# Split float32r down projection for half of each expert chunk, tail buffers placed in the weight slots, and the key/value columns of w_in loaded from the Scalar queue

A Trainium2 kernel in raw Bass, reviewed for correctness before it was run.

## The reference

~~~python
import jax, jax.numpy as jnp
from jax import lax
import numpy as np
D_MODEL = 1024
BATCH = 1
SEQ = 1024
DEPTH = 1
GRID_W = 64
CTX_LEN = 256
HEAD_DIM = 64
N_Q_HEADS = 12
N_KV_HEADS = 4
Q_PER_KV = N_Q_HEADS // N_KV_HEADS
ATTN_WIDTH = N_Q_HEADS * HEAD_DIM
KV_WIDTH = N_KV_HEADS * HEAD_DIM
N_FOURIER_GROUPS = 4
FOURIER_GROUP_DIM = 64
FOURIER_WIDTH = N_FOURIER_GROUPS * FOURIER_GROUP_DIM
MIX_WIDTH = FOURIER_WIDTH + ATTN_WIDTH
IN_WIDTH = FOURIER_WIDTH + ATTN_WIDTH + 2 * KV_WIDTH
Q_BLOCK = 128
ROPE_BASE = 10000.0
N_EXPERTS = 16
EC_CAPACITY_FACTOR = 2
D_EXPERT = 2048
N_MOD = 6
NORM_EPS = 1e-6
kernel_name = "hymba_fnet_gqa_ec_moe_dit"
def rms_norm(x, g):
    xf = x.astype(jnp.float32)
    y = xf * lax.rsqrt(jnp.mean(xf * xf, axis=-1, keepdims=True) + NORM_EPS)
    return (y * g.astype(jnp.float32)).astype(x.dtype)
def modulate(x, g, shift, scale):
    return rms_norm(x, g) * (1 + scale) + shift
def split_projection(p):
    f = p[..., :FOURIER_WIDTH]
    q = p[..., FOURIER_WIDTH:FOURIER_WIDTH + ATTN_WIDTH]
    k = p[..., FOURIER_WIDTH + ATTN_WIDTH:FOURIER_WIDTH + ATTN_WIDTH + KV_WIDTH]
    v = p[..., FOURIER_WIDTH + ATTN_WIDTH + KV_WIDTH:]
    return f, q, k, v
def fourier_mix(f, w_four):
    B, N = f.shape[:2]
    fg = f.reshape(B, N, N_FOURIER_GROUPS, FOURIER_GROUP_DIM).astype(jnp.float32)
    y = jnp.fft.fftn(fg, axes=(1, 3), norm="ortho").real.astype(f.dtype)
    y = jnp.einsum('bngc,gcd->bngd', y, w_four)
    return y.reshape(B, N, FOURIER_WIDTH)
def rope_1d(x, pos):
    half = x.shape[-1] // 2
    freqs = ROPE_BASE ** (-jnp.arange(half, dtype=jnp.float32) / half)
    ang = pos.astype(jnp.float32)[:, None] * freqs[None, :]
    cos = jnp.cos(ang)[None, :, None, :]
    sin = jnp.sin(ang)[None, :, None, :]
    x1 = x[..., :half].astype(jnp.float32)
    x2 = x[..., half:].astype(jnp.float32)
    return jnp.concatenate([x1 * cos - x2 * sin, x1 * sin + x2 * cos], axis=-1).astype(x.dtype)
def axial_rope(x, row, col):
    h = HEAD_DIM // 2
    return jnp.concatenate([rope_1d(x[..., :h], row), rope_1d(x[..., h:], col)], axis=-1)
def heads(t, n_heads, g):
    B, N = t.shape[:2]
    return rms_norm(t.reshape(B, N, n_heads, HEAD_DIM), g)
def gqa_block(qi, k_all, v_all):
    s = jnp.einsum('bqkgd,bskd->bkgqs', qi, k_all).astype(jnp.float32) * (HEAD_DIM ** -0.5)
    p = jax.nn.softmax(s, axis=-1).astype(v_all.dtype)
    return jnp.einsum('bkgqs,bskd->bqkgd', p, v_all)
def latent_attention(q, k_lat, v_lat, k_ctx, v_ctx):
    B, N = q.shape[:2]
    k_all = jnp.concatenate([k_lat, k_ctx], axis=1)
    v_all = jnp.concatenate([v_lat, v_ctx], axis=1)
    nb = N // Q_BLOCK
    qb = q.reshape(B, nb, Q_BLOCK, N_KV_HEADS, Q_PER_KV, HEAD_DIM).swapaxes(0, 1)
    o = lax.map(lambda qi: gqa_block(qi, k_all, v_all), qb)
    return o.swapaxes(0, 1).reshape(B, N, ATTN_WIDTH)
def context_attention(q, k, v):
    B, L = q.shape[:2]
    qg = q.reshape(B, L, N_KV_HEADS, Q_PER_KV, HEAD_DIM)
    return gqa_block(qg, k, v).reshape(B, L, ATTN_WIDTH)
def expert_choice_ffn(h, w_router, w_gate, w_up, w_down):
    B, N, D = h.shape
    cap = EC_CAPACITY_FACTOR * N // N_EXPERTS
    aff = jax.nn.softmax(jnp.einsum('bnd,de->bne', h, w_router).astype(jnp.float32), axis=-1)
    gates, idx = lax.top_k(aff.swapaxes(1, 2), cap)
    bidx = jnp.arange(B)[:, None, None]
    xe = h[bidx, idx]
    hid = jax.nn.silu(jnp.einsum('becd,edf->becf', xe, w_gate)) * jnp.einsum('becd,edf->becf', xe, w_up)
    ye = jnp.einsum('becf,efd->becd', hid, w_down) * gates[..., None].astype(h.dtype)
    return jnp.zeros_like(h).at[bidx, idx].add(ye)
def setup_inputs(seed: int = 0) -> dict:
    key = jax.random.key(seed)
    ks = jax.random.split(key, 20)
    f32 = jnp.float32
    nrm = lambda k, shp, s: jax.random.normal(k, shp, f32) * s
    return {
        "x": nrm(ks[0], (BATCH, SEQ, D_MODEL), 1.0),
        "c": nrm(ks[1], (BATCH, D_MODEL), 1.0),
        "ctx": nrm(ks[2], (BATCH, CTX_LEN, D_MODEL), 1.0),
        "c_ctx": nrm(ks[3], (D_MODEL,), 1.0),
        "w_mod": nrm(ks[4], (DEPTH, D_MODEL, N_MOD * D_MODEL), 0.5 * D_MODEL ** -0.5),
        "b_mod": nrm(ks[5], (DEPTH, N_MOD * D_MODEL), 0.02),
        "norm_mix_g": 1.0 + nrm(ks[6], (DEPTH, D_MODEL), 0.1),
        "norm_ffn_g": 1.0 + nrm(ks[7], (DEPTH, D_MODEL), 0.1),
        "w_in": nrm(ks[8], (DEPTH, D_MODEL, IN_WIDTH), D_MODEL ** -0.5),
        "w_four": nrm(ks[9], (DEPTH, N_FOURIER_GROUPS, FOURIER_GROUP_DIM, FOURIER_GROUP_DIM), FOURIER_GROUP_DIM ** -0.5),
        "q_norm_g": 1.0 + nrm(ks[10], (DEPTH, HEAD_DIM), 0.1),
        "k_norm_g": 1.0 + nrm(ks[11], (DEPTH, HEAD_DIM), 0.1),
        "w_out": nrm(ks[12], (DEPTH, MIX_WIDTH, D_MODEL), MIX_WIDTH ** -0.5),
        "w_router": nrm(ks[13], (DEPTH, D_MODEL, N_EXPERTS), D_MODEL ** -0.5),
        "w_gate": nrm(ks[14], (DEPTH, N_EXPERTS, D_MODEL, D_EXPERT), D_MODEL ** -0.5),
        "w_up": nrm(ks[15], (DEPTH, N_EXPERTS, D_MODEL, D_EXPERT), D_MODEL ** -0.5),
        "w_down": nrm(ks[16], (DEPTH, N_EXPERTS, D_EXPERT, D_MODEL), D_EXPERT ** -0.5),
        "final_norm_g": 1.0 + nrm(ks[17], (D_MODEL,), 0.1),
    }
def reference(x, c, ctx, c_ctx, w_mod, b_mod, norm_mix_g, norm_ffn_g, w_in, w_four,
              q_norm_g, k_norm_g, w_out, w_router, w_gate, w_up, w_down, final_norm_g):
    B, N, _ = x.shape
    rows = N // GRID_W
    row = jnp.repeat(jnp.arange(rows, dtype=jnp.int32), GRID_W)
    col = jnp.tile(jnp.arange(GRID_W, dtype=jnp.int32), rows)
    for l in range(DEPTH):
        last = l == DEPTH - 1
        mod_x = (jax.nn.silu(c) @ w_mod[l] + b_mod[l])[:, None, :]
        mod_c = (jax.nn.silu(c_ctx) @ w_mod[l] + b_mod[l])[None, None, :]
        sh1, sc1, g1, sh2, sc2, g2 = jnp.split(mod_x, N_MOD, axis=-1)
        csh1, csc1, cg1, csh2, csc2, cg2 = jnp.split(mod_c, N_MOD, axis=-1)
        hx = modulate(x, norm_mix_g[l], sh1, sc1)
        hc = modulate(ctx, norm_mix_g[l], csh1, csc1)
        fx, qx, kx, vx = split_projection(hx @ w_in[l])
        fc, qc, kc, vc = split_projection(hc @ w_in[l])
        qx = axial_rope(heads(qx, N_Q_HEADS, q_norm_g[l]), row, col)
        kx = axial_rope(heads(kx, N_KV_HEADS, k_norm_g[l]), row, col)
        vx = vx.reshape(B, N, N_KV_HEADS, HEAD_DIM)
        kc = heads(kc, N_KV_HEADS, k_norm_g[l])
        vc = vc.reshape(B, ctx.shape[1], N_KV_HEADS, HEAD_DIM)
        attn_x = latent_attention(qx, kx, vx, kc, vc)
        four_x = fourier_mix(fx, w_four[l])
        x = x + g1 * (jnp.concatenate([four_x, attn_x], axis=-1) @ w_out[l])
        x = x + g2 * expert_choice_ffn(modulate(x, norm_ffn_g[l], sh2, sc2),
                                       w_router[l], w_gate[l], w_up[l], w_down[l])
        if not last:
            qc = heads(qc, N_Q_HEADS, q_norm_g[l])
            attn_c = context_attention(qc, kc, vc)
            four_c = fourier_mix(fc, w_four[l])
            ctx = ctx + cg1 * (jnp.concatenate([four_c, attn_c], axis=-1) @ w_out[l])
            ctx = ctx + cg2 * expert_choice_ffn(modulate(ctx, norm_ffn_g[l], csh2, csc2),
                                                w_router[l], w_gate[l], w_up[l], w_down[l])
    return rms_norm(x, final_norm_g)
_drawn_inputs = setup_inputs
def setup_inputs(seed=0):
    import zlib
    import numpy as np
    out = dict(_drawn_inputs(seed))
    spreads = {}
    factors = {'ctx': 8.0,
     'c_ctx': 3.504,
     'b_mod': 4.156,
     'norm_mix_g': 4.409,
     'norm_ffn_g': 3.05,
     'q_norm_g': 8.0,
     'k_norm_g': 8.0}
    for name, (base, spread) in spreads.items():
        noise = np.random.default_rng([zlib.crc32(name.encode()), seed]).standard_normal(out[name].shape)
        drawn = base * np.exp(spread * noise) if base else spread * noise
        out[name] = __import__('jax').numpy.asarray(drawn.astype(out[name].dtype))
    for name, factor in factors.items():
        out[name] = (out[name] * factor).astype(out[name].dtype)
    return out
~~~

## The kernel before

This version passed the check below.

Parts that the change does not touch are left out, as marked.

~~~python
from contextlib import ExitStack
import numpy as np
import concourse.bass as bass
from concourse import mybir
P = 128
D = 1024
N = 1024
L = 256
HD = 64
NQ, NKV = 12, 4
REP = NQ // NKV
FG, FD = 4, 64
FW = FG * FD
QW, KW = NQ * HD, NKV * HD
IN = FW + QW + 2 * KW
QK = QW + KW
NH = NQ + NKV
E = 16
DE = 2048
CAP = 2 * N // E
GRID = 64
EPS = 1e-6
ROOT = float(D) ** 0.5
KD = D // P
TL, TC = N // P, L // P
TS = TL + TC
KEYS = N + L
HALF = N // 2 + 1
UC = 512
UM = 256
SCALE = HD ** -0.5 * HD
# ... lines 32 to 34 left out
ALU = mybir.AluOpType
ACT = mybir.ActivationFunctionType
AX = mybir.AxisListType.X
INPUTS = ["x", "c", "ctx", "c_ctx", "w_mod", "b_mod", "norm_mix_g", "norm_ffn_g", "w_in", "w_four",
# ... lines 39 to 56 left out
def build(nc, a, out):
    ctx = ExitStack()
    def dram(name, shape, dt):
        return nc.dram_tensor(name, shape, dt, kind="Internal").ap()
    def sem(name):
        return ctx.enter_context(nc.semaphore(name))
    def sb(name, shape, dt=F32, where=ctx):
        return where.enter_context(nc.sbuf_tensor(name, shape, dt))
# ... lines 65 to 77 left out
    with ctx:
        psum = ctx.enter_context(nc.psum_tensor("banks", [P, 8, 512], F32))
# ... lines 80 to 85 left out
        K = ExitStack()
# ... lines 87 to 90 left out
        A = ExitStack()
# ... lines 92 to 109 left out
        rot = sq
        c_wide = xt[:, :].rearrange("p (k n) -> p k n", n=P)
        hlq = sb("hlq", [P, NQ, 2, 2, HD], F32R, A)
        hlk = sb("hlk", [P, NKV, 2, HD], F32R, A)
        qst = sb("qst", [P, NQ, 2, P], F32, A)
        c_rows = qst[0:2, :, :, :].rearrange("p h a n -> p (h a n)")
        row_unit = [unit[i][:, :, :] for i in range(2)] + [win[:, :, i * UM:(i + 1) * UM] for i in range(6)]
        s = {n: sem(n) for n in (
            "ident_done", "f_done", "small_in", "tables_in", "vec_t", "silu_done", "wide_done", "c_row_done", "c_col_done", "cols_done",
            "win_in", "x_in", "ss_done", "rstd_done", "xn_done", "xT_done", "hTa", "hTb", "proj_done",
            "prj_done", "pool_qk", "ss16_done", "rstd16_done", "hl_done", "pool_v", "v_done", "qkt_done",
            "qkt_act", "qkt_dve", "q_out", "row_mm", "row_done", "unit_used", "norm_row_in",
            "mean_done", "dve_order", "pool_order", "eps_done")}
        unit_in = [sem(f"unit_in{i}") for i in range(2)]
        row_in = [sem(f"row_in{i}") for i in range(8)]
        NC_UNITS, NR_UNITS = 2 * D // UM, 4 * D // UM
        def pipeline(eng, stages):
            def step(s_, par):
                for stage, ahead in stages:
# ... lines 129 to 143 left out
        XT, PJ, QT = 0, 2, 5
        ROW_BANKS = (0, 1, 7, 2, 3, 4)
        EARLY = 5
        QTG = 7
        with nc.Block() as block:
            @block.sync
            def _(sp):
                for r, v in ((0, a["c"].rearrange("b (k p) -> (b k) p", p=P)), (KD, a["c_ctx"].rearrange("(k p) -> k p", p=P)),
                             (2 * KD, a["b_mod"][0][0:2 * D].rearrange("(k p) -> k p", p=P)),
                             (4 * KD, a["norm_mix_g"][0].rearrange("(k p) -> k p", p=P))):
                    sp.dma_start(vec[r:r + v.shape[0], :], v).then_inc(s["small_in"], 16)
                sp.dma_start(xt[:, :], ctx_d[0]).then_inc(s["x_in"], 16)
                for u in range(NC_UNITS):
                    if u >= 2:
                        sp.wait_ge(s["unit_used"], u - 1)
                    sp.dma_start(unit[u % 2][:, :, :], w_mod[:, :, u * UM:(u + 1) * UM]).then_inc(unit_in[u % 2], 16)
                for c in (2, 1, 0):
                    sp.dma_start(win[:, :, c * 512:(c + 1) * 512], w_in[:, :, c * 512:(c + 1) * 512]).then_inc(s["win_in"], 16)
                    if c == 2:
                        sp.dma_start(g_qk[:, 0, :], row(a["q_norm_g"][0])).then_inc(s["tables_in"], 16)
                        sp.dma_start(g_qk[:, 1, :], row(a["k_norm_g"][0])).then_inc(s["tables_in"], 16)
                        sp.dma_start(rope[:, :, :, :], a["rope"].rearrange("a (t p) d -> p a t d", p=P)).then_inc(s["q_out"], 16)
                def mod_unit(u):
                    sp.dma_start(row_unit[u % 8], w_mod[:, :, (NC_UNITS + u) * UM:(NC_UNITS + u + 1) * UM]).then_inc(row_in[u % 8], 16)
                def prep(n, par, kind):
                    if isinstance(n, int) and n == 0:
                        return
                    src = ctx_d[n] if kind == "ctx" else x_d[n - TC]
                    sp.wait_ge(s["xn_done"], n)
                    sp.dma_start(xt[:, :], src).then_inc(s["x_in"], 16)
                    if isinstance(n, int) and n == TC + 1:
                        sp.dma_start(rows[:, :, :].rearrange("p a d -> p (a d)"), row(a["b_mod"][0][2 * D:6 * D])).then_inc(s["norm_row_in"], 16)
# ... lines 176 to 178 left out
                def three(n, par, kind):
# ... lines 180 to 184 left out
                    if isinstance(n, int) and n == TS - 2:
                        sp.wait_ge(s["proj_done"], TS)
                        for u in range(2, 8):
                            mod_unit(u)
                        sp.wait_ge(s["xT_done"], 2 * TS)
                        sp.dma_start(xn[:, :], row(a["norm_ffn_g"][0])).then_inc(s["norm_row_in"], 16)
                pipeline(sp, ((prep, 2), (three, -2)))
                for u in range(8, NR_UNITS):
                    sp.wait_ge(s["row_mm"], u - 7)
                    mod_unit(u)
                sp.wait_ge(s["q_out"], 16 * (TL + 1))
            @block.gpsimd
            def _(pool):
# ... lines 198 to 207 left out
                def prep(n, par, kind):
                    pool.wait_ge(s["ss_done"], n + 1)
                    after(pool, s["xn_done"], n)
                    pool.tensor_tensor(stat[:, 1:2], stat[:, 0:1], eps_c[:, 1:2], ALU.add).then_inc(s["mean_done"], 1)
                    pool.wait_ge(s["mean_done"], n + 1)
                    pool.tensor_tensor(stat[:, 2:3], stat[:, 1:2], eps_c[:, 0:1], ALU.pow).then_inc(s["rstd_done"], 1)
                def norm(n, par, kind):
                    c0 = 0 if kind == "lat" else QW
# ... lines 216 to 218 left out
                    pool.tensor_tensor(sq[:, c0:QK], prj[:, FW + c0:FW + QK], prj[:, FW + c0:FW + QK], ALU.mult).then_inc(s["pool_qk"], 1)
                    pool.tensor_copy(vs[:, n, :, 0, :], prj[:, FW + QK:IN].rearrange("p (h d) -> p h d", d=HD)).then_inc(s["pool_v"], 1)
                    if kind == "lat":
                        pool.tensor_copy(f_tok[:, n - TC, :], prj[:, 0:FW]).then_inc(s["f_done"], 1)
                    pool.wait_ge(s["ss16_done"], n + 1)
                    after(pool, s["hl_done"], n)
                    pool.tensor_tensor(ss[:, 1, h0:NH], ss[:, 0, h0:NH], ss[:, 3, h0:NH], ALU.add).then_inc(s["eps_done"], 1)
                    pool.wait_ge(s["eps_done"], n + 2)
                    pool.tensor_tensor(ss[:, 0, h0:NH], ss[:, 1, h0:NH], ss[:, 2, h0:NH], ALU.pow).then_inc(s["rstd16_done"], 1)
                pipeline(pool, ((norm, -1), (prep, 2)))
            @block.scalar
            def _(act):
                act.wait_ge(s["vec_t"], 1)
                act.activation(c_sig[:, :, :].rearrange("p k j -> p j k"),
                               psum[:, 6, 0:2 * KD].rearrange("p (j k) -> p j k", k=KD), ACT.Silu).then_inc(s["silu_done"], 1)
                for u in range(NC_UNITS):
                    act.wait_ge(s["unit_used"], u + 1)
                    act.activation(c_rows[:, u * UM:(u + 1) * UM], psum[0:2, u % 2, 0:UM], ACT.Copy).then_inc(s["c_row_done"], 1)
                def prep(n, par, kind):
                    act.wait_ge(s["x_in"], 16 * (n + 1))
                    after(act, s["rstd_done"], n)
                    act.activation(junk[:, :], xt[:, :], ACT.Square, accum_out=stat[:, 0:1]).then_inc(s["ss_done"], 1)
                def turn(n, par, kind):
                    act.wait_ge(s["xT_done"], 2 * n + 1)
                    after(act, s["proj_done"], n - 1)
                    if isinstance(n, int) and n == 0:
                        act.wait_ge(s["cols_done"], 2)
                    j = 1 if kind == "ctx" else 0
                    for k in range(KD // 2):
                        i = act.activation(ht[par][:, k, :], psum[:, XT, k * P:(k + 1) * P], ACT.Identity,
                                           scale=mod_col[:, 0, j, k:k + 1], bias=mod_col[:, 1, j, k:k + 1])
                    i.then_inc(s["hTa"], 1)
                def two(n, par, kind):
                    act.wait_ge(s["proj_done"], n + 1)
                    c0 = 0 if kind == "lat" else FW + QW
                    after(act, s["pool_v"], n)
# ... lines 255 to 257 left out
                    pj = psum[:, PJ:PJ + 3, :].rearrange("p a n -> p (a n)")
                    act.activation(prj[:, c0:IN], pj[:, c0:IN], ACT.Copy).then_inc(s["prj_done"], 1)
                def three(n, par, kind):
                    base = (n - TC) * QTG + TC
                    if kind == "ctx":
                        act.wait_ge(s["qkt_done"], n + 1)
                        act.activation(ks[:, 0:2, bass.ds(n * P, P)],
                                       psum[:, QT, 0:2 * P].rearrange("p (h n) -> p h n", n=P), ACT.Copy).then_inc(s["qkt_act"], 4)
                        return
                    act.wait_ge(s["q_out"], (n - TC + 1) * 16)
                    for j in range(0, QTG, 2):
                        act.wait_ge(s["qkt_done"], base + j + 1)
                        src = psum[:, QT, :].rearrange("p (h n) -> p h n", n=P)
                        dst = ks[:, :, bass.ds(n * P, P)] if j == 0 else \
                            qst[:, 2 * (j - 1):2 * j, :, :].rearrange("p h a n -> p (h a) n")
                        act.activation(dst, src, ACT.Copy).then_inc(s["qkt_act"], 1)
                pipeline(act, ((three, -2), (turn, 1), (prep, 2), (two, 0)))
            @block.vector
            def _(dve):
# ... lines 277 to 293 left out
                CH = {"lat": 5, "ctx": 2}
                def prep(n, par, kind):
                    dve.wait_ge(s["rstd_done"], n + 1)
                    after(dve, s["xT_done"], 2 * n)
                    dve.tensor_scalar(xn[:, :], xt[:, :], stat[:, 2:3], ROOT, ALU.mult, ALU.mult).then_inc(s["xn_done"], 1)
                def turn(n, par, kind):
                    dve.wait_ge(s["xT_done"], 2 * n + 2)
                    after(dve, s["proj_done"], n - 1)
                    j = 1 if kind == "ctx" else 0
                    for k in range(KD // 2, KD):
                        i = dve.tensor_scalar(ht[par][:, k, :], psum[:, XT + 1, (k - KD // 2) * P:(k - KD // 2 + 1) * P],
                                              mod_col[:, 0, j, k:k + 1], mod_col[:, 1, j, k:k + 1], ALU.mult, ALU.add)
                    i.then_inc(s["hTb"], 1)
                def norm(n, par, kind):
                    if isinstance(n, int) and n == 0:
                        dve.wait_ge(s["tables_in"], 16 * 2)
                        dve.wait_ge(s["q_out"], 16)
                    if isinstance(n, int) and n == TS - 2:
                        dve.wait_ge(s["xn_done"], TS)
                        dve.tensor_copy(c_wide, c_sig[:, :, 0:1].broadcast_to([P, KD, P])).then_inc(s["wide_done"], 1)
                    c0 = 0 if kind == "lat" else QW
# ... lines 315 to 362 left out
                    if kind == "lat":
                        dve.tensor_tensor(hlq[:, :, 1, :, :], vq, hlq[:, :, 0, :, :].bitcast(F32), ALU.subtract)
                    dve.tensor_tensor(hlk[:, :, 1, :], hv(v[:, QW:QK]), hlk[:, :, 0, :].bitcast(F32), ALU.subtract).then_inc(s["hl_done"], 1)
                    assert count[0] == CH[kind]
                def three(n, par, kind):
# ... lines 368 to 392 left out
            def _(pe):
# ... lines 394 to 397 left out
                for u in range(NC_UNITS):
                    pe.wait_ge(unit_in[u % 2], 16 * (u // 2 + 1))
                    if u >= 2:
                        pe.wait_ge(s["c_row_done"], u - 1)
# ... lines 402 to 409 left out
                def turn(n, par, kind):
                    pe.wait_ge(s["xn_done"], n + 1)
                    after(pe, s["hTa"], n)
                    after(pe, s["hTb"], n)
                    for k in range(KD):
                        i = pe.transpose(psum[:, XT + k // 4, (k % 4) * P:(k % 4 + 1) * P], xn[:, k * P:(k + 1) * P], ident[:, :])
                        if k % 4 == 3:
                            i.then_inc(s["xT_done"], 1)
                def two(n, par, kind):
                    pe.wait_ge(s["hTa"], n + 1)
                    pe.wait_ge(s["hTb"], n + 1)
                    if isinstance(n, int) and n in (0, TC):
                        pe.wait_ge(s["win_in"], 16 if n == 0 else 48)
                    after(pe, s["prj_done"], n)
                    for c in ((1, 0, 2) if kind == "lat" else (2,)):
                        for k in range(KD):
                            i = pe.matmul(psum[:, PJ + c, :], ht[par][:, k, :], win[:, k, c * 512:(c + 1) * 512],
                                          start=(k == 0), stop=(k == KD - 1))
                    i.then_inc(s["proj_done"], 1)
                def mod_row(u):
                    if u == 0:
                        pe.wait_ge(s["wide_done"], 1)
                        pe.wait_ge(s["hTa"], TS)
                        pe.wait_ge(s["hTb"], TS)
                    if u == 3:
                        pe.wait_ge(s["prj_done"], TS)
# ... lines 436 to 476 left out
def nc_phase_b(nc, ctx, sem, sb, a, K, psum, ident, ones, rows, aff, eps_c, ks, vs, f_tok, y_t,
               q_d, h2_d, acc_d, x_d):
    G1, SH2, SC2, G2 = range(4)
    F = ExitStack()
# ... lines 481 to 486 left out
    with nc.Block() as block:
# ... lines 488 to 512 left out
        def _(act):
            for c in range(2):
                for i in range(2):
                    act.wait_ge(s["g_mm"], 2 * c + i + 1)
                    act.activation(gt[:, c, i, 0:HALF - 1], psum[:, 2 * c + i, :], ACT.Copy).then_inc(s["g_done"], 1)
            for c in range(2):
                act.wait_ge(s["y_mm"], 3 * c + 1)
                act.activation(y_t[:, c, 0:HALF - 1], psum[:, 2 * c, :], ACT.Copy).then_inc(s["y_done"], 1)
        @block.tensor
        def _(pe):
# ... lines 523 to 539 left out
            for c in range(2):
                for (bank, lo, hi, b) in ((2 * c, 0, 512, 1), (2 * c + 1, 1, 512, 2), (7, 512, 513, 1)):
                    o = psum[:, bank, 0:hi - lo] if bank < 7 else psum[:, 7, c:c + 1]
                    pe.matmul(o, ab[:, c, 0, :], gt[:, c, 0, lo:hi], start=True, stop=False)
                    pe.matmul(o, ab[:, c, b, :], gt[:, c, 1, lo:hi], start=False, stop=True).then_inc(s["y_mm"], 1)
    F.close()
    B = ExitStack()
# ... lines 547 to 574 left out
    CH = [(0, 512), (512, 1024), (1024, KEYS)]
    NCH = len(CH)
    NS = NCH * NQ
    KT = TS
    NT = KT * NKV
    PTB, OB, MB = 4, 6, 7
# ... lines 581 to 614 left out
    with nc.Block() as block:
# ... lines 616 to 667 left out
        def _(act):
            def step(t, prev, cur):
                use = use_numbers(prev, cur)
                fl = flushes(prev, cur)
                for i in range(NQ):
                    its = items(i, prev, cur)
                    ex = behind(t, i, prev, cur)
                    for c in range(NCH + 1):
# ... lines 676 to 685 left out
                        if c == 0 and i in fl:
                            G = 4 * t + fl[i]
# ... lines 688 to 710 left out
                    if prev and i == 6:
                        act.wait_ge(s["x2_done"], 2 * t)
                        after(act, s["rstd_done"], t - 1)
                        act.activation(junk2[:, :], x2[:, :], ACT.Square, accum_out=st2[:, 0:1]).then_inc(s["ss_done"], 1)
                    if prev and i == 10:
                        act.wait_ge(s["neg_done"], t)
                        act.activation(lg[:, 1, :], psum[:, MB, 0:E], ACT.Exp, bias=st2[:, 3:4], scale=1.0,
                                       accum_out=lg[:, 2, 0:1]).then_inc(s["lexp"], 1)
                    if prev and i == 11:
                        act.wait_ge(s["misc_mm"], misc(t, use["AF"]) + 1)
                        act.activation(aff[:, bass.ds((t - 1) * P, P)], psum[0:E, MB, 0:P], ACT.Copy).then_inc(s["misc_free"], 1)
            schedule(step, act)
        @block.vector
        def _(dve):
            def step(t, prev, cur):
# ... lines 726 to 734 left out
                for i in range(NQ):
                    its = items(i, prev, cur)
                    for c in range(NCH + 1):
# ... lines 738 to 745 left out
                        if c < len(its):
                            k = its[c]
                            dve.wait_ge(s["hi_done"], NT * t + k + 1)
                            dve.tensor_tensor(ptl[:, k % 4, :], psum[:, PTB + k % 2, 0:REP * P], pth[:, k % 4, :].bitcast(F32),
                                              ALU.subtract).then_inc(s["lo_done"], 1)
                        if c == 0 and i in fl:
                            G = 4 * t + fl[i]
# ... lines 753 to 770 left out
                    if prev and i in (4, 5):
# ... lines 772 to 774 left out
                        if j == 0:
                            dve.wait_ge(s["x_in"], 16 * t)
                            after(dve, s["x2_out"], 16 * (t - 1))
                            after(dve, s["h2a"], t - 1)
# ... lines 779 to 781 left out
                    if prev and i == 7:
                        dve.wait_ge(s["rstd_done"], t)
                        after(dve, s["h2_out"], 16 * (t - 1))
                        dve.scalar_tensor_tensor(out=h2[:, :], in0=x2[:, :], scalar=st2[:, 2:3], in1=rows[:, SC2, :],
# ... lines 786 to 798 left out
        def _(pe):
            def step(t, prev, cur):
                use = use_numbers(prev, cur)
                fl = flushes(prev, cur)
                def times(k):
                    n = NT * t + k
                    g, kt = k // KT, k % KT
                    pe.wait_ge(s["lo_done"], n + 1)
                    if kt == 0:
                        after(pe, s["osum_done"], 4 * t + g)
# ... lines 809 to 814 left out
                for i in range(NQ):
                    its = items(i, prev, cur)
                    for c in range(NCH + 1):
                        if cur and c < NCH:
# ... lines 819 to 825 left out
                            pe.matmul(o, qt[:, i, 0, :], ks[:, i // 3, lo:hi], start=True, stop=False)
                            pe.matmul(o, qt[:, i, 1, :], ks[:, i // 3, lo:hi], start=False, stop=True).then_inc(s["s_done"], 1)
                        if c == 0 and i in fl:
                            k0 = KT * (fl[i] + 1)
                            times(k0 - 2)
                            times(k0 - 1)
                            G = 4 * t + fl[i]
# ... lines 833 to 836 left out
                        if c < len(its):
# ... lines 838 to 842 left out
                            if not (isinstance(t, int) and t == 0 and k < 2):
                                pe.wait_ge(s["lo_done"], n - 1)
                            for r in range(REP):
                                ins = pe.transpose(psum[:, PTB + k % 2, r * P:(r + 1) * P],
# ... lines 847 to 850 left out
                    if prev and i in (4, 5):
                        j = i - 4
                        if isinstance(t, int) and t == 1 and j == 0:
                            pe.wait_ge(s["w_in"], 16 * 6)
                        pe.wait_ge(s["mix_done"], 4 * t)
                        pe.wait_ge(s["ymix_done"], t)
# ... lines 857 to 878 left out
def nc_phase_m(nc, ctx, sem, sb, a, psum, ident, rows, aff, eps_c, h2_d, acc_d, w_gate, w_up, w_down, out_d):
    G1, SH2, SC2, G2 = range(4)
    M = ExitStack()
    NU = 4
    CH = KD * UC // 2
    NJ = DE // UC
# ... lines 885 to 889 left out
    gcol = sb("gcol", [P, E], F32, M)
    idx_g = sb("idx_g", [P, 1], U32, M)
    idx_s = sb("idx_s", [P, 1], U32, M)
    gate_s = sb("gate_s", [P, 1], F32, M)
    xe = sb("xe", [P, D], F32, M)
    x_hi, x_lo = (sb(f"x_{n}", [P, KD, P], F32R, M) for n in ("hi", "lo"))
    w_hi, w_lo = ([[sb(f"w_{n}{i}{c}", [P, CH], F32R, M) for c in range(2)] for i in range(2)] for n in ("hi", "lo"))
    sil = [sb(f"sil{i}", [P, UC], F32, M) for i in range(2)]
    hid = [sb(f"hid{i}", [P, UC], F32, M) for i in range(2)]
    hidt = [sb(f"hidt{i}", [P, UC // P, P], F32, M) for i in range(2)]
    ysc = sb("ysc", [P, D], F32, M)
    carry = sb("carry", [P, 2], F32, M)
    fgain = sb("fgain", [P, D], F32, M)
    xa = [sb(f"xa{i}", [P, D], F32, M) for i in range(4)]
    sqj = sb("sqj", [P, D], F32, M)
    fst = sb("fst", [P, TL, 3], F32, M)
    s = {n: sem("m_" + n) for n in (
        "top_order", "carried", "top_done", "top_t", "cols_done", "idx_g", "x_in", "x_mm", "x_a", "x_b",
        "gate_mm", "up_mm", "sil_done", "hid_done", "ht_mm", "ht_done", "down_mm", "y_done", "y_out", "sel_done",
        "hi_done", "lo_done", "fg_in", "a_done", "mean", "rstd", "norm_done", "out_done")}
    unit_in = [sem(f"munit_in{i}") for i in range(NU)]
    NX = 4
    xa_in = [sem(f"xa_in{i}") for i in range(NX)]
    xa_out = [sem(f"xa_out{i}") for i in range(NX)]
    Y, HB, XB = 4, 6, 7
    def arrived(e, k):
        v = 3 * NJ // NU * e + k // NU + 1
        return 16 * (v - 1 if k % NU == 2 and not (isinstance(e, int) and e == 0 and k <= 2) else v)
    with nc.Block() as block:
        @block.sync
        def _(sp):
            def load(e, k, src, cols):
                dst = unit[k % NU][:, :].rearrange("p (k n) -> p k n", n=cols)
                if k >= NU or not (isinstance(e, int) and e == 0):
# ... lines 924 to 926 left out
                    else:
                        sp.wait_ge(s["lo_done"], 4 * (NJ * le + lk // 3) + 2 * (lk % 3) + 2)
                sp.dma_start(dst, src).then_inc(unit_in[k % NU], 16)
            def expert(e, first):
                for j in range(NJ):
                    c = slice(j * UC, (j + 1) * UC)
# ... lines 933 to 936 left out
                    elif not first:
                        load(e, 2, w_down[e - 1][:, 4 * (NJ - 1):4 * NJ, :], D)
            sp.dma_start(fgain[:, :], a["final_norm_g"].partition_broadcast(P)).then_inc(s["fg_in"], 16)
            expert(0, True)
            with sp.Fori(1, E) as e:
# ... lines 942 to 944 left out
            for t in range(TL):
                if t >= NX:
                    sp.wait_ge(xa_out[t % NX], 16 * (t // NX))
                sp.dma_start(xa[t % NX][:, :], acc_d.rearrange("(t p) d -> t p d", p=P)[t]).then_inc(xa_in[t % NX], 16)
        @block.gpsimd
        def _(pool):
# ... lines 951 to 955 left out
            def gather(e):
# ... lines 957 to 961 left out
                pool.indirect_dma_start(out=xe[:, :], out_offset=None, in_=h2_d,
                                        in_offset=bass.IndirectOffsetOnAxis(ap=idx_g[:, 0:1], axis=0)).then_inc(s["x_in"], 16)
            def scatter(e):
                after(pool, s["y_out"], 16 * e)
# ... lines 966 to 979 left out
            for t in range(TL):
                pool.wait_ge(s["a_done"], t + 1)
                pool.tensor_tensor(fst[:, t, 1:2], fst[:, t, 0:1], eps_c[:, 1:2], ALU.add).then_inc(s["mean"], 1)
                pool.wait_ge(s["mean"], t + 1)
                pool.tensor_tensor(fst[:, t, 2:3], fst[:, t, 1:2], eps_c[:, 0:1], ALU.pow).then_inc(s["rstd"], 1)
        @block.scalar
        def _(act):
            def x_part(e, half):
                act.wait_ge(s["x_mm"], 2 * e + half + 1)
                after(act, s["up_mm"], NJ * e)
                act.activation(x_hi[:, 4 * half:4 * half + 4, :].rearrange("p k n -> p (k n)"), psum[:, XB, :], ACT.Copy).then_inc(s["x_a"], 1)
            def split(e, j, which, c):
                k0 = 3 * j + which
                if c == 0:
                    act.wait_ge(unit_in[k0 % NU], arrived(e, k0))
                    after(act, s["up_mm" if which else "gate_mm"], NJ * e + j)
                act.activation(w_hi[which][c][:, :], unit[k0 % NU][:, c * CH:(c + 1) * CH], ACT.Copy).then_inc(s["hi_done"], 1)
            def gate(e, j):
                st = NJ * e + j
                act.wait_ge(s["gate_mm"], st + 1)
                if not (isinstance(e, int) and e == 0 and j < 2):
                    act.wait_ge(s["hid_done"], st - 1)
                act.activation(sil[j % 2][:, :], psum[:, 2 * (j % 2), :], ACT.Silu).then_inc(s["sil_done"], 1)
            def turn(e, j):
                st = NJ * e + j
                act.wait_ge(s["ht_mm"], st + 1)
                if not (isinstance(e, int) and e == 0 and j < 2):
                    act.wait_ge(s["down_mm"], st - 1)
                act.activation(hidt[j % 2][:, :, :].rearrange("p k n -> p (k n)"), psum[:, HB, :], ACT.Copy).then_inc(s["ht_done"], 1)
            def expert(e, first, last):
                for j in range(NJ):
                    gate(e, j)
                    if j > 0:
                        turn(e, j - 1)
                    elif not first:
                        turn(e - 1, NJ - 1)
                    if j < NJ - 1 or not last:
                        en, jn = (e, j + 1) if j < NJ - 1 else (e + 1, 0)
                        for which, c in ((0, 0), (0, 1), (1, 0), (1, 1)):
                            if j == NJ - 1 and which == 1:
                                x_part(en, c)
                            split(en, jn, which, c)
            for which, c in ((0, 0), (0, 1), (1, 0), (1, 1)):
                if which == 0:
                    x_part(0, c)
                split(0, 0, which, c)
            expert(0, True, False)
            with act.Fori(1, E - 1) as e:
                expert(e, False, False)
            expert(E - 1, False, True)
            turn(E - 1, NJ - 1)
            def store(t):
                act.wait_ge(s["norm_done"], t + 1)
                act.dma_start(out_d[t], xa[t % NX][:, :]).then_inc(xa_out[t % NX], 16)
            for t in range(TL):
                act.wait_ge(xa_in[t % NX], 16 * (t // NX + 1))
                after(act, s["a_done"], t)
                act.activation(sqj[:, :], xa[t % NX][:, :], ACT.Square, accum_out=fst[:, t, 0:1]).then_inc(s["a_done"], 1)
                if t >= 1:
                    store(t - 1)
            store(TL - 1)
            for i in range(NX):
                act.wait_ge(xa_out[i], 16 * (TL // NX))
        @block.vector
        def _(dve):
            dve.wait_ge(s["fg_in"], 16)
            dve.tensor_scalar(fgain[:, :], fgain[:, :], ROOT, None, ALU.mult)
            for r in range(CAP // 8):
# ... lines 1048 to 1057 left out
            def x_part(e, half):
                dve.wait_ge(s["x_a"], 2 * e + half + 1)
                k = slice(4 * half, 4 * half + 4)
                dve.tensor_tensor(x_lo[:, k, :].rearrange("p k n -> p (k n)"), psum[:, XB, :],
                                  x_hi[:, k, :].bitcast(F32).rearrange("p k n -> p (k n)"), ALU.subtract).then_inc(s["x_b"], 1)
            def split(e, j, which, c):
                dve.wait_ge(s["hi_done"], 4 * (NJ * e + j) + 2 * which + c + 1)
                dve.tensor_tensor(w_lo[which][c][:, :], unit[(3 * j + which) % NU][:, c * CH:(c + 1) * CH],
                                  w_hi[which][c][:, :].bitcast(F32), ALU.subtract).then_inc(s["lo_done"], 1)
            def hidden(e, j):
                st = NJ * e + j
                dve.wait_ge(s["sil_done"], st + 1)
                dve.wait_ge(s["up_mm"], st + 1)
                if not (isinstance(e, int) and e == 0 and j < 2):
                    dve.wait_ge(s["ht_mm"], st - 1)
                dve.tensor_tensor(hid[j % 2][:, :], sil[j % 2][:, :], psum[:, 2 * (j % 2) + 1, :], ALU.mult).then_inc(s["hid_done"], 1)
            def result(e):
                dve.wait_ge(s["down_mm"], NJ * (e + 1))
                dve.wait_ge(s["sel_done"], e + 1)
                after(dve, s["y_out"], 16 * e)
                dve.scalar_tensor_tensor(out=ysc[:, :], in0=psum[:, Y:Y + 2, :].rearrange("p a n -> p (a n)"), scalar=gate_s[:, 0:1],
                                         in1=rows[:, G2, :], op0=ALU.mult, op1=ALU.mult).then_inc(s["y_done"], 1)
            def expert(e, first, last):
                for j in range(NJ):
                    ahead = j < NJ - 1 or not last
                    en, jn = (e, j + 1) if j < NJ - 1 else (e + 1, 0)
                    if ahead:
                        split(en, jn, 0, 0)
                        split(en, jn, 0, 1)
                    hidden(e, j)
                    if ahead:
                        for c in range(2):
                            if j == NJ - 1:
                                x_part(en, c)
                            split(en, jn, 1, c)
                    if j == 0 and not first:
                        result(e - 1)
            for which, c in ((0, 0), (0, 1), (1, 0), (1, 1)):
                if which == 0:
                    x_part(0, c)
                split(0, 0, which, c)
            expert(0, True, False)
            with dve.Fori(1, E - 1) as e:
                expert(e, False, False)
            expert(E - 1, False, True)
            result(E - 1)
            for t in range(TL):
                dve.wait_ge(s["rstd"], t + 1)
                dve.scalar_tensor_tensor(out=xa[t % NX][:, :], in0=xa[t % NX][:, :], scalar=fst[:, t, 2:3], in1=fgain[:, :],
                                         op0=ALU.mult, op1=ALU.mult).then_inc(s["norm_done"], 1)
        @block.tensor
        def _(pe):
            pe.wait_ge(s["top_done"], 1)
            pe.transpose(psum[:, 0, 0:E], top[:, :], ident[0:E, 0:E]).then_inc(s["top_t"], 1)
            pe.transpose(psum[:, 1, 0:E], topf[:, :], ident[0:E, 0:E]).then_inc(s["top_t"], 1)
            def x_turn(e, half):
                if half == 0:
                    pe.wait_ge(s["x_in"], 16 * (e + 1))
                    after(pe, s["x_b"], 2 * e)
                else:
# ... lines 1118 to 1121 left out
            def project(e, j, which):
                st = NJ * e + j
                if which == 0:
                    if j == 0:
                        pe.wait_ge(s["x_b"], 2 * e + 2)
                    if not (isinstance(e, int) and e == 0 and j < 2):
                        pe.wait_ge(s["sil_done"], st - 1)
                    elif j == 0:
                        pe.wait_ge(s["cols_done"], 2)
                elif not (isinstance(e, int) and e == 0 and j < 2):
                    pe.wait_ge(s["hid_done"], st - 1)
                for k in range(KD):
                    if k % 4 == 0:
                        pe.wait_ge(s["lo_done"], 4 * st + 2 * which + k // 4 + 1)
                    hi, lo = (w[which][k // 4][:, (k % 4) * UC:(k % 4 + 1) * UC] for w in (w_hi, w_lo))
                    for x_, w_ in ((x_hi, hi), (x_hi, lo), (x_lo, hi)):
                        i = pe.matmul(psum[:, 2 * (j % 2) + which, :], x_[:, k, :], w_, start=(k == 0 and w_ is hi and x_ is x_hi),
                                      stop=(k == KD - 1 and x_ is x_lo))
                i.then_inc(s["up_mm" if which else "gate_mm"], 1)
            def turn(e, j):
                st = NJ * e + j
                pe.wait_ge(s["hid_done"], st + 1)
                after(pe, s["ht_done"], st)
                for k in range(4):
                    i = pe.transpose(psum[:, HB, k * P:(k + 1) * P], hid[j % 2][:, k * P:(k + 1) * P], ident[:, :])
                i.then_inc(s["ht_mm"], 1)
            def down(e, j, en, kn, parts):
                st = NJ * e + j
                if 0 in parts:
                    pe.wait_ge(s["ht_done"], st + 1)
                    pe.wait_ge(unit_in[kn % NU], arrived(en, kn))
                    if j == 0:
                        after(pe, s["y_done"], e)
                u = unit[kn % NU][:, :].rearrange("p (k n) -> p k n", n=D)
                for h in parts:
                    for k in range(4):
                        i = pe.matmul(psum[:, Y + h, :], hidt[j % 2][:, k, :], u[:, k, h * 512:(h + 1) * 512],
                                      start=(j == 0 and k == 0), stop=(j == NJ - 1 and k == 3))
                if 1 in parts:
                    i.then_inc(s["down_mm"], 1)
            def expert(e, first, last):
                for j in range(NJ):
                    project(e, j, 0)
                    if j > 0:
                        turn(e, j - 1)
                    elif not first:
                        turn(e - 1, NJ - 1)
# ... lines 1169 to 1187 left out
def kernel(**inputs):
# ... lines 1189 to 1192 left out
    for name, v in {**{n: inputs[n] for n in INPUTS}, **constants()}.items():
        v = np.ascontiguousarray(v)
        arrays[f"in_{name}"] = v
        args[name] = nc.dram_tensor(f"in_{name}", v.shape, mybir.dt.from_np(v.dtype), kind="ExternalInput").ap()
    out = nc.dram_tensor("out", (1, N, D), F32, kind="ExternalOutput").ap()
# ... lines 1198 to 1200 left out
~~~

## The change

The change speeds up the expert phase by running half of each down-projection chunk as three float32r matmuls on hi/lo halves of the activations and weights, while the other half stays in plain fp32. SBUF for the new `h_hi`, `h_lo`, `d_hi` and `d_lo` comes from the final-norm buffers, which now lie in the expert weight slots `unit[1]` to `unit[3]`; all eight output tiles can then be loaded without rotation. In the first phase the key/value third of `w_in` is issued from the Scalar queue at the start with its own semaphore, so that this load need not wait behind the modulation weights.

~~~diff
--- before.py
+++ after.py
@@ -115,9 +115,9 @@
         c_rows = qst[0:2, :, :, :].rearrange("p h a n -> p (h a n)")
         row_unit = [unit[i][:, :, :] for i in range(2)] + [win[:, :, i * UM:(i + 1) * UM] for i in range(6)]
         s = {n: sem(n) for n in (
             "ident_done", "f_done", "small_in", "tables_in", "vec_t", "silu_done", "wide_done", "c_row_done", "c_col_done", "cols_done",
-            "win_in", "x_in", "ss_done", "rstd_done", "xn_done", "xT_done", "hTa", "hTb", "proj_done",
+            "win_in", "win_kv_in", "x_in", "ss_done", "rstd_done", "xn_done", "xT_done", "hTa", "hTb", "proj_done",
             "prj_done", "pool_qk", "ss16_done", "rstd16_done", "hl_done", "pool_v", "v_done", "qkt_done",
             "qkt_act", "qkt_dve", "q_out", "row_mm", "row_done", "unit_used", "norm_row_in",
             "mean_done", "dve_order", "pool_order", "eps_done")}
         unit_in = [sem(f"unit_in{i}") for i in range(2)]
@@ -156,11 +156,11 @@
                 for u in range(NC_UNITS):
                     if u >= 2:
                         sp.wait_ge(s["unit_used"], u - 1)
                     sp.dma_start(unit[u % 2][:, :, :], w_mod[:, :, u * UM:(u + 1) * UM]).then_inc(unit_in[u % 2], 16)
-                for c in (2, 1, 0):
+                for c in (1, 0):
                     sp.dma_start(win[:, :, c * 512:(c + 1) * 512], w_in[:, :, c * 512:(c + 1) * 512]).then_inc(s["win_in"], 16)
-                    if c == 2:
+                    if c == 1:
                         sp.dma_start(g_qk[:, 0, :], row(a["q_norm_g"][0])).then_inc(s["tables_in"], 16)
                         sp.dma_start(g_qk[:, 1, :], row(a["k_norm_g"][0])).then_inc(s["tables_in"], 16)
                         sp.dma_start(rope[:, :, :, :], a["rope"].rearrange("a (t p) d -> p a t d", p=P)).then_inc(s["q_out"], 16)
                 def mod_unit(u):
@@ -227,8 +227,9 @@
                     pool.tensor_tensor(ss[:, 0, h0:NH], ss[:, 1, h0:NH], ss[:, 2, h0:NH], ALU.pow).then_inc(s["rstd16_done"], 1)
                 pipeline(pool, ((norm, -1), (prep, 2)))
             @block.scalar
             def _(act):
+                act.dma_start(win[:, :, 1024:IN], w_in[:, :, 1024:IN]).then_inc(s["win_kv_in"], 16)
                 act.wait_ge(s["vec_t"], 1)
                 act.activation(c_sig[:, :, :].rearrange("p k j -> p j k"),
                                psum[:, 6, 0:2 * KD].rearrange("p (j k) -> p j k", k=KD), ACT.Silu).then_inc(s["silu_done"], 1)
                 for u in range(NC_UNITS):
@@ -418,9 +419,9 @@
                 def two(n, par, kind):
                     pe.wait_ge(s["hTa"], n + 1)
                     pe.wait_ge(s["hTb"], n + 1)
                     if isinstance(n, int) and n in (0, TC):
-                        pe.wait_ge(s["win_in"], 16 if n == 0 else 48)
+                        pe.wait_ge(s["win_kv_in" if n == 0 else "win_in"], 16 if n == 0 else 32)
                     after(pe, s["prj_done"], n)
                     for c in ((1, 0, 2) if kind == "lat" else (2,)):
                         for k in range(KD):
                             i = pe.matmul(psum[:, PJ + c, :], ht[par][:, k, :], win[:, k, c * 512:(c + 1) * 512],
@@ -895,21 +896,23 @@
     x_hi, x_lo = (sb(f"x_{n}", [P, KD, P], F32R, M) for n in ("hi", "lo"))
     w_hi, w_lo = ([[sb(f"w_{n}{i}{c}", [P, CH], F32R, M) for c in range(2)] for i in range(2)] for n in ("hi", "lo"))
     sil = [sb(f"sil{i}", [P, UC], F32, M) for i in range(2)]
     hid = [sb(f"hid{i}", [P, UC], F32, M) for i in range(2)]
-    hidt = [sb(f"hidt{i}", [P, UC // P, P], F32, M) for i in range(2)]
+    h_hi, h_lo = ([sb(f"h_{n}{i}", [P, 2, P], F32R, M) for i in range(2)] for n in ("hi", "lo"))
+    hidt = [sb(f"hidt{i}", [P, 2, P], F32, M) for i in range(2)]
+    d_hi, d_lo = ([sb(f"d_{n}{i}", [P, D], F32R, M) for i in range(2)] for n in ("hi", "lo"))
     ysc = sb("ysc", [P, D], F32, M)
     carry = sb("carry", [P, 2], F32, M)
     fgain = sb("fgain", [P, D], F32, M)
-    xa = [sb(f"xa{i}", [P, D], F32, M) for i in range(4)]
-    sqj = sb("sqj", [P, D], F32, M)
+    xa = [unit[1 + t // 4][:, t % 4 * D:(t % 4 + 1) * D] for t in range(TL)]
+    sqj = unit[3][:, 0:D]
     fst = sb("fst", [P, TL, 3], F32, M)
     s = {n: sem("m_" + n) for n in (
         "top_order", "carried", "top_done", "top_t", "cols_done", "idx_g", "x_in", "x_mm", "x_a", "x_b",
         "gate_mm", "up_mm", "sil_done", "hid_done", "ht_mm", "ht_done", "down_mm", "y_done", "y_out", "sel_done",
-        "hi_done", "lo_done", "fg_in", "a_done", "mean", "rstd", "norm_done", "out_done")}
+        "hi_done", "lo_done", "d_hi_done", "d_lo_done", "h_lo_done", "fg_in", "a_done", "mean", "rstd", "norm_done", "out_done")}
     unit_in = [sem(f"munit_in{i}") for i in range(NU)]
-    NX = 4
+    NX = TL
     xa_in = [sem(f"xa_in{i}") for i in range(NX)]
     xa_out = [sem(f"xa_out{i}") for i in range(NX)]
     Y, HB, XB = 4, 6, 7
     def arrived(e, k):
@@ -1004,16 +1007,24 @@
                 st = NJ * e + j
                 act.wait_ge(s["ht_mm"], st + 1)
                 if not (isinstance(e, int) and e == 0 and j < 2):
                     act.wait_ge(s["down_mm"], st - 1)
-                act.activation(hidt[j % 2][:, :, :].rearrange("p k n -> p (k n)"), psum[:, HB, :], ACT.Copy).then_inc(s["ht_done"], 1)
+                act.activation(h_hi[j % 2][:, :, :].rearrange("p k n -> p (k n)"), psum[:, HB, 0:2 * P], ACT.Copy)
+                act.activation(hidt[j % 2][:, :, :].rearrange("p k n -> p (k n)"), psum[:, HB, 2 * P:4 * P], ACT.Copy).then_inc(s["ht_done"], 1)
+            def split_down(e, j, en, kn):
+                act.wait_ge(unit_in[kn % NU], arrived(en, kn))
+                after(act, s["down_mm"], NJ * e + j)
+                for c in range(2):
+                    act.activation(d_hi[c][:, :], unit[kn % NU][:, c * D:(c + 1) * D], ACT.Copy).then_inc(s["d_hi_done"], 1)
             def expert(e, first, last):
                 for j in range(NJ):
                     gate(e, j)
                     if j > 0:
                         turn(e, j - 1)
+                        split_down(e, j - 1, e, 3 * j + 2)
                     elif not first:
                         turn(e - 1, NJ - 1)
+                        split_down(e - 1, NJ - 1, e, 2)
                     if j < NJ - 1 or not last:
                         en, jn = (e, j + 1) if j < NJ - 1 else (e + 1, 0)
                         for which, c in ((0, 0), (0, 1), (1, 0), (1, 1)):
                             if j == NJ - 1 and which == 1:
@@ -1027,8 +1038,9 @@
             with act.Fori(1, E - 1) as e:
                 expert(e, False, False)
             expert(E - 1, False, True)
             turn(E - 1, NJ - 1)
+            split_down(E - 1, NJ - 1, E, 0)
             def store(t):
                 act.wait_ge(s["norm_done"], t + 1)
                 act.dma_start(out_d[t], xa[t % NX][:, :]).then_inc(xa_out[t % NX], 16)
             for t in range(TL):
@@ -1063,8 +1075,17 @@
             def split(e, j, which, c):
                 dve.wait_ge(s["hi_done"], 4 * (NJ * e + j) + 2 * which + c + 1)
                 dve.tensor_tensor(w_lo[which][c][:, :], unit[(3 * j + which) % NU][:, c * CH:(c + 1) * CH],
                                   w_hi[which][c][:, :].bitcast(F32), ALU.subtract).then_inc(s["lo_done"], 1)
+            def split_down(e, j, en, kn):
+                st = NJ * e + j
+                dve.wait_ge(s["ht_done"], st + 1)
+                dve.tensor_tensor(h_lo[j % 2][:, :, :].rearrange("p k n -> p (k n)"), psum[:, HB, 0:2 * P],
+                                  h_hi[j % 2][:, :, :].bitcast(F32).rearrange("p k n -> p (k n)"), ALU.subtract).then_inc(s["h_lo_done"], 1)
+                for c in range(2):
+                    dve.wait_ge(s["d_hi_done"], 2 * st + c + 1)
+                    dve.tensor_tensor(d_lo[c][:, :], unit[kn % NU][:, c * D:(c + 1) * D], d_hi[c][:, :].bitcast(F32),
+                                      ALU.subtract).then_inc(s["d_lo_done"], 1)
             def hidden(e, j):
                 st = NJ * e + j
                 dve.wait_ge(s["sil_done"], st + 1)
                 dve.wait_ge(s["up_mm"], st + 1)
@@ -1080,8 +1101,12 @@
             def expert(e, first, last):
                 for j in range(NJ):
                     ahead = j < NJ - 1 or not last
                     en, jn = (e, j + 1) if j < NJ - 1 else (e + 1, 0)
+                    if j > 0:
+                        split_down(e, j - 1, e, 3 * j + 2)
+                    elif not first:
+                        split_down(e - 1, NJ - 1, e, 2)
                     if ahead:
                         split(en, jn, 0, 0)
                         split(en, jn, 0, 1)
                     hidden(e, j)
@@ -1099,8 +1124,9 @@
             expert(0, True, False)
             with dve.Fori(1, E - 1) as e:
                 expert(e, False, False)
             expert(E - 1, False, True)
+            split_down(E - 1, NJ - 1, E, 0)
             result(E - 1)
             for t in range(TL):
                 dve.wait_ge(s["rstd"], t + 1)
                 dve.scalar_tensor_tensor(out=xa[t % NX][:, :], in0=xa[t % NX][:, :], scalar=fst[:, t, 2:3], in1=fgain[:, :],
@@ -1141,23 +1167,30 @@
             def turn(e, j):
                 st = NJ * e + j
                 pe.wait_ge(s["hid_done"], st + 1)
                 after(pe, s["ht_done"], st)
+                after(pe, s["h_lo_done"], st)
                 for k in range(4):
                     i = pe.transpose(psum[:, HB, k * P:(k + 1) * P], hid[j % 2][:, k * P:(k + 1) * P], ident[:, :])
                 i.then_inc(s["ht_mm"], 1)
             def down(e, j, en, kn, parts):
                 st = NJ * e + j
                 if 0 in parts:
-                    pe.wait_ge(s["ht_done"], st + 1)
-                    pe.wait_ge(unit_in[kn % NU], arrived(en, kn))
+                    pe.wait_ge(s["h_lo_done"], st + 1)
+                    pe.wait_ge(s["d_lo_done"], 2 * st + 2)
                     if j == 0:
                         after(pe, s["y_done"], e)
                 u = unit[kn % NU][:, :].rearrange("p (k n) -> p k n", n=D)
                 for h in parts:
-                    for k in range(4):
-                        i = pe.matmul(psum[:, Y + h, :], hidt[j % 2][:, k, :], u[:, k, h * 512:(h + 1) * 512],
-                                      start=(j == 0 and k == 0), stop=(j == NJ - 1 and k == 3))
+                    c = slice(h * 512, (h + 1) * 512)
+                    for k in range(2):
+                        hi, lo = h_hi[j % 2][:, k, :], h_lo[j % 2][:, k, :]
+                        pe.matmul(psum[:, Y + h, :], hi, d_hi[k][:, c], start=(j == 0 and k == 0), stop=False)
+                        pe.matmul(psum[:, Y + h, :], hi, d_lo[k][:, c], start=False, stop=False)
+                        pe.matmul(psum[:, Y + h, :], lo, d_hi[k][:, c], start=False, stop=False)
+                    for k in (2, 3):
+                        i = pe.matmul(psum[:, Y + h, :], hidt[j % 2][:, k - 2, :], u[:, k, c],
+                                      start=False, stop=(j == NJ - 1 and k == 3))
                 if 1 in parts:
                     i.then_inc(s["down_mm"], 1)
             def expert(e, first, last):
                 for j in range(NJ):
~~~

## The check

The check is the build for the chip, then a run in the instruction-level simulator with its race detector on. The run must end, and the outputs must be finite and agree with the reference within bounds. The ways it can end:

A. it passes
B. a data race: two accesses to the same memory (SBUF, PSUM or DRAM) that nothing orders, a PSUM bank conflict among them
C. a semaphore race: a wait that different increments can meet, or an increment or clear that is not ordered with a wait and can change what the wait sees
D. deadlock or hang: instructions wait on each other for ever, whether the build finds the cycle, the simulator stops, or the run times out
E. NaN or inf turns up in an output or on the way
F. wrong values: finite, but they differ from the reference by more than the check allows
G. a read of memory that was never written or still holds another tile's data, or an access out of bounds
H. the build refuses the kernel: no space, an operand or instruction that the hardware rules do not allow, or a check of the builder such as low-precision accumulation
I. the chip stops the program with an error

## The review, before the run

**Down operands, riskiest first.** Let st = NJ·e+j.
- `h_hi[j%2]` and `hidt[j%2]` are written by ACT after `act.wait_ge(s["down_mm"], st - 1)`, so the matmuls of st−2 are finished. DVE's read of `h_hi` at st−2 is covered too, because that `down` waited for `h_lo_done`.
- The first of the two ACT copies carries no increment. The second does, on the same in-order engine. The old code relies on the same pattern for `hTa`.
- `h_lo[j%2]` is written after `ht_done >= st+1`, which sits behind the same `down_mm` wait.
- `d_hi` and `d_lo` hold a single chunk. ACT waits `after(act, s["down_mm"], NJ * e + j)`, so `down(st-1)` has ended. DVE writes `d_lo` only after `d_hi_done >= 2*st+c+1`, which lies behind that wait.

**Counts.** Per chunk there are two `d_hi_done`, two `d_lo_done` and one `h_lo_done`. The waits are `2*st+c+1`, `2*st+2` and `st+1`. Each of these semaphores has one producer. All 64 chunks are split on both engines, the last by `split_down(E - 1, NJ - 1, E, 0)`.

**Weight arrival.** PE no longer waits on `unit_in` for down chunks. It waits on `d_lo_done`, then DVE on `d_hi_done`, then ACT on `arrived(en, kn)`, so its fp32 read of `u[:, 2:4]` is ordered. For (E,0), `arrived` gives 16·49; slot 0 receives three loads per expert plus that one, which agrees.

**PSUM bank HB.** ACT reads both halves, then DVE reads the first half after `ht_done`. The next transposes wait for `ht_done` and the added `after(pe, s["h_lo_done"], st)`. No two engines meet in the bank. DVE's subtraction has one PSUM input.

**Deadlock.** At step st DVE begins with `split_down(st-1)`.
- It needs ACT's turn and split in ACT step st. These need `project(st,0)`, PE `turn(st-1)` and `down(st-2)`.
- PE `turn(st-1)` needs `hidden(st-1)` and `h_lo_done >= st-1`, both from earlier DVE steps.
- `project(st,1)` needs nothing of DVE step st: its `lo_done` comes from step st−1 and its `hid_done` from step st−2.
- Chunk 3·st+2 reuses the slot of up(st−1), freed in DVE step st−2.
- `result(e-1)` follows the split that its last `down` needs.

No cycle appears. The part of the PE `expert` body that is left out could place `down` before or after `project(e, j, 1)` without closing one.

**Tail aliases.** `xa` fills `unit[1]` and `unit[2]` exactly (4·1024 = 4096 columns each); `sqj` is in `unit[3]`.
- The last contents are k=9, 10 and 11 of expert 15; the final down chunk is in slot 0.
- `acc_d` can be loaded only after the last scatter, so SP must wait for `y_out`. That wait falls in lines not shown, and the old version needed it as well.
- It follows `result(E-1)`, which follows every split and matmul, so the slots are free.
- With NX = 8 each `xa_in` and `xa_out` semaphore is used once and waited at 16.

**First phase.** The ACT load covers columns 1024:1536, the same as the old c=2. PE waits `win_kv_in` 16 at n=0 and `win_in` 32 at n=TC, the full total of its two loads. `mod_unit` overwrites `win` only after `proj_done >= TS`. The g_qk and rope loads still happen once.

**Space and build.** Added: 16 KiB for `d_*` and 4 KiB for `h_*`. Removed: 16 KiB for `xa`, 4 KiB for `sqj`, 2 KiB for `hidt`. The net is 2 KiB less per partition. Twelve more semaphores should stay below the 256 on the core, of which some are reserved.

**Layout and numerics.** Blocks 0–1 pair with `d_hi[0..1]`, blocks 2–3 with `hidt[k-2]` and `u[:, 2:4]`. Each bank gets one start per expert, on the first hi·hi product at j=0. Only lo·lo is dropped, as in the gate and up projections that already pass. float32r and fp32 matmuls share an accumulation group, but both add fp32 into the same full-width PSUM elements.

**Least trusted:** the tail buffers over live weight slots, since the ordering SP wait is not visible.

A 0.88, B 0.04, C 0.01, D 0.02, E 0.005, F 0.015, G 0.01, H 0.015, I 0.005

Forecast: A.

## The result

The version passed the check.

## Which parts matter

Each of these was run through the same check:

- the change without its part at lines 903 to 1008 (from `xa = [sb(f"xa{i}", [P, D], F32, M) for i in range(4)]`) of the kernel before: was refused by the build ("AssertionError: ran out of SBUF while allocating tensor xa1 (dt.float32[128, 1024]); need 4096B, have 3136B (base=226208, top=229344) /   line 1225, in kernel: build(nc, args, out) /   line 474, in build: nc_phase_m(nc, ctx, sem, sb, a, psum, ident, rows, aff, eps_c, h2_d, acc_d, w_gate, w_up, w_down, out_d)")
- the change without its part at lines 1067 to 1103 (from `def hidden(e, j):`) of the kernel before: deadlocked ("DeadlockException: Deadlock detected! / simulate(): machine quiescent with 7 timeline(s) still parked — deadlock: /   core 0 I-5970: parked on SemWait { wait: SyncWait { sync_type: semaphore, id: 210, ant_name: Some("m_down_mm"), wait_mode: sem_ge_imm, wait_value: Some(1), wait_reg: None }, receive_overhead_ns: 0 }")
- the change without its part at lines 1145 to 1159 (from `for k in range(4):`) of the kernel before: was refused by the build ("IndexError: index 2 for dimension 1 is out of range [0, 2) for [128, 2, 128]. Note bass does not support negative indexing. /   line 1134, in nc_phase_m: @block.tensor /   line 1207, in _: expert(0, True, False)")

## Why

The full version passed with the race detector on. Three runs with a part left out bear on space, progress and shapes. The ordering arguments below come from the code.

**Single-buffered `d_hi` and `d_lo`.** Let st = NJ·e+j.
- ACT writes `d_hi` after `act.wait_ge(unit_in[kn % NU], arrived(en, kn))` and `after(act, s["down_mm"], NJ * e + j)`, so `down(st-1)` has finished with the buffer.
- DVE waits for `2 * st + c + 1` copies before it subtracts.
- PE waits for `2 * st + 2` subtractions.
- With two increments per chunk on each semaphore, the values match on every trip.
- A PE wait of `2 * st + 1` would let the k=1 matmuls read `d_lo[1]` while DVE may still be writing it (not run).

**The dropped arrival wait.** PE still reads `u[:, k, c]` for k = 2 and 3 straight from the weight slot. The chain `d_lo_done`, `d_hi_done`, `unit_in` replaces the old wait. `down_mm` in turn covers all readers of the slot, because `down` cannot start before DVE has finished.

**Progress.** Without the DVE part, the run deadlocked with a waiter parked on `m_down_mm` at 1. In code order, `down` at st = 0 waits for `h_lo_done` to reach 1 before its matmuls, and `down_mm` is raised only after them. The only increment of `h_lo_done` is in the DVE part that was removed, so `down_mm` stays at 0. Which instruction printed the wait is not settled. ACT's own turn at st = 1 stands before its first wait for that value and needs a transpose that PE cannot reach. A load whose wait is in lines left out is a candidate.

**Bank HB.** ACT evacuates both halves, then DVE rereads the first half after `ht_done`. The new `after(pe, s["h_lo_done"], st)` keeps the next transposes away. DVE's program order also helps: `hidden` at st follows `split_down` of st−1, and the PE turn waits for that `hid_done`. No run removed the new wait alone.

**Shapes.** Leaving out the PE part was refused with "index 2 for dimension 1 is out of range [0, 2) for [128, 2, 128]". The old loop over four blocks of `hidt` no longer fits, so the halved tile and the new matmul loop must come together.

**Space.** Separate `xa` buffers were refused at `xa1`: "need 4096B, have 3136B". `xa0` had fitted, so 7232 B were free before it. Placing `xa` and `sqj` in `unit[1]` to `unit[3]` needs only the 96 B of `fst` there, which leaves 7136 B. The aliasing is therefore what makes room for the split operands.

**The tail alias.** `xa` fills two slots of 4096 columns exactly. ACT writes `sqj` in `unit[3]` only after `xa_in`, so after the first tail load. That load must follow the last scatter to read a complete `acc_d`, and the scatter follows `result(E-1)`, which waits for all 64 `down_mm`. The SP wait itself is in lines left out. The race detector's silence supports it, but no run isolates it.

**Key/value load.** The ACT load covers columns 1024 to 1536 and has its own semaphore. The two remaining loads give `win_in` a total of 32, and PE waits for 32. Had the old 48 stayed, PE would have waited for ever (not run).

**Numerics.** For blocks 0 and 1 the only hi/lo product left out is lo·lo, as in the gate and up projections. One start per bank and expert opens the sum. The pass shows the error is within bounds, but not by how much.

## On a chip

The first ACT copy in `turn` has no increment of its own: the second copy's `ht_done` stands for both. The skill's PSUM page calls the ScalarE queue strict FIFO, but nothing shown measures on a chip that the first copy's data has landed by then. Whether the change is faster, and how float32r products behave on silicon beside fp32 ones in one sum, rests on nothing shown.

## The review in hindsight

The forecast was right. The step that decided it was following the dropped `unit_in` wait through "PE no longer waits on `unit_in` for down chunks. It waits on `d_lo_done`, then DVE on `d_hi_done`, then ACT on `arrived(en, kn)`", together with the count of two increments per chunk.

The space sum, 2 KiB less per partition, follows from the tile sizes in the code, and no run tests it by itself. Together with the figures of the refused build it gives 7136 B free against 5088 B before the change. The deadlock run bears out that PE's progress hangs on DVE's `split_down`.

The place named as least trusted, the tail buffers over the weight slots, held. Its ordering was inferred from the data dependence through `acc_d`, since the wait is in lines left out, and the review said so.

## What to carry to other kernels

When a consumer's direct wait on a load is replaced by a wait on a derived product, walk the chain back to the load and check that the consumer's completion still covers every new reader of the slot. When a producer is added on another engine, count its increments over every trip, the one after the loop included: leaving the DVE part out here stopped the kernel. When buffers are moved onto others to make room, work out both the bytes and the event that frees the old contents.
